# A change to a kernel

A Trainium2 kernel in raw Bass. Each change is traced through the code before it is run; then its result is given, and at the end why.

## The inputs

From the reference program:

~~~python
D_MODEL = 1024
BATCH = 1
SEQ = 256
DEPTH = 2
HEAD_DIM = 64
MIX_WIDTH = D_MODEL
DIFF_WIDTH = MIX_WIDTH // 2
MOBA_WIDTH = MIX_WIDTH - DIFF_WIDTH
DIFF_HEADS = DIFF_WIDTH // (2 * HEAD_DIM)
DIFF_V_DIM = 2 * HEAD_DIM
MOBA_HEADS = MOBA_WIDTH // HEAD_DIM
PROJ_WIDTH = 3 * DIFF_WIDTH + 3 * MOBA_WIDTH
N_BIAS_HEADS = DIFF_HEADS + MOBA_HEADS
D_FF = ((8 * D_MODEL // 3 + 127) // 128) * 128
CONV_WIDTH = 3
DIFF_Q_BLOCK = 128
MOBA_BLOCK = 256
MOBA_TOPK = 3
MOBA_Q_CHUNK = 64
REL_BUCKETS = 32
REL_MAX_EXACT = REL_BUCKETS // 2
REL_MAX_DISTANCE = 1024
NORM_EPS = 1e-6
GRID_W = 64
CTX_LEN = 256
CONV_W = 1024
CONV_K = 3
N_HEADS = 8
N_KV_HEADS = 2
HEAD_DIM_2 = 128
GROUP = N_HEADS // N_KV_HEADS
Q_BLOCK = 128
ROPE_THETA = 10000.0
ROPE_AXIS_DIM = HEAD_DIM_2 // 2
ROPE_PAIRS = ROPE_AXIS_DIM // 2
ATTN_SCALE = HEAD_DIM_2 ** -0.5
GLA_HEADS = 4
GLA_DK = D_MODEL // 2
GLA_DV = D_MODEL
GLA_DKH = GLA_DK // GLA_HEADS
GLA_DVH = GLA_DV // GLA_HEADS
GLA_RANK = 16
def setup_inputs(seed=0):
    out = dict(first_inputs(seed))
    for name, value in second_inputs(seed + 1).items():
        if name != "x":
            out[name + "_2"] = value
    return out
def setup_inputs(seed=0):
    import zlib
    import numpy as np
    out = dict(_drawn_inputs(seed))
    spreads = {}
    factors = {'qk_norm_g': 3.873,
     'diff_subln_g': 4.694,
     'ln_ffn_g': 3.244,
     'conv_b': 3.219,
     'g_post_2': 16.659,
     'q_norm_g_2': 33.803,
     'k_norm_g_2': 30.843,
     'b_decay_fwd_2': 21.482,
     'b_decay_bwd_2': 8.0,
     'gla_norm_g_2': 32.101,
     'b_gate_2': 8.0}
    for name, (base, spread) in spreads.items():
        noise = np.random.default_rng([zlib.crc32(name.encode()), seed]).standard_normal(out[name].shape)
        drawn = base * np.exp(spread * noise) if base else spread * noise
        out[name] = __import__('jax').numpy.asarray(drawn.astype(out[name].dtype))
    for name, factor in factors.items():
        out[name] = (out[name] * factor).astype(out[name].dtype)
    return out
~~~

## The kernel

This version passes the check below. Parts that the changes do not touch are left out, as marked.

~~~python
import concourse.bass as bass
from concourse import mybir
import math
from itertools import chain
import numpy as np
F32 = mybir.dt.float32
F32R = mybir.dt.float32r
U8 = mybir.dt.uint8
I32 = mybir.dt.int32
ALU = mybir.AluOpType
ACT = mybir.ActivationFunctionType
AX = mybir.AxisListType
ADD, SUB, MUL, MAX, MIN = ALU.add, ALU.subtract, ALU.mult, ALU.max, ALU.min
EPS = 1e-6
# ... lines 15 to 49 left out
def V(ap, *dims, off=0):
    return bass.AP(ap.tensor, ap.offset + off, [list(ap.ap[0])] + [list(d) for d in dims])
# ... lines 52 to 56 left out
        self.eng, self.met, self.last = eng, {}, None
        self.counts = isinstance(eng, Counter)
    def tick(self, signal, *names):
        signal.n += signal.step
        for name in names:
            signal.at[name] = signal.n
        self.last = (signal, signal.n)
        return signal.sem, signal.step
    def free(self, bank, name):
        self.last = (bank, bank.at[name])
        return bank.sem, 1
    def wait_ge(self, signal, name):
        value = name if isinstance(name, int) else signal.at.get(name, 1) if self.counts else signal.at[name]
        if self.met.get(id(signal), 0) < value:
            self.met[id(signal)] = value
            self.eng.wait_ge(signal.sem, value)
# ... lines 73 to 105 left out
class Schedule:
# ... lines 107 to 135 left out
    def split_upto(self, n):
        while self.order is not None and self.splits <= n and self.splits < len(self.order):
# ... lines 138 to 141 left out
            if self.order[u][3] == "split":
# ... lines 143 to 152 left out
                self.add("split", u)
            self.splits += 1
    def get_w(self, name, idx, cols=1024, kind="split"):
# ... lines 156 to 296 left out
    def qkv(self, l, made=()):
        pend = None
        for sec in range(6):
            for i, _ in enumerate(self.group_n(("qkv", l, sec), f"w_in{l}", sec, (0, 1), LO4, (f"a{l}",),
                                               made=() if sec else made)):
                if i == 2 and pend is not None:
                    self.qk_turn(l, pend)
# ... lines 304 to 309 left out
                if i == 3:
# ... lines 311 to 314 left out
                    else:
                        pend = sec
                        if sec in (0, 4):
                            self.qk_scale(l, sec)
# ... lines 319 to 322 left out
                if i == 0 and pend in (1, 3):
                    self.qk_scale(l, pend)
                if i == 1 and sec == 5:
                    self.qk_turn(l, pend)
# ... lines 327 to 329 left out
    def qk_scale(self, l, sec):
        self.add("qk_scale", l, sec)
        for t in range(2):
            self.give(("qkv", l, sec, t))
    def qk_turn(self, l, sec):
        for half in range(2):
            n = self.take(LO4, ("qkf", l, sec, half))
            self.add("qk_turn", l, sec, half)
# ... lines 338 to 393 left out
    def begun(self, turned):
# ... lines 395 to 401 left out
        self.add("bias_rows")
# ... lines 403 to 409 left out
    def block1(self, l):
# ... lines 411 to 452 left out
        for j in range(FF_TILES + 2):
# ... lines 454 to 463 left out
            if j == 1 and l == 0:
                self.add("ctx_in")
                self.add("consts")
# ... lines 467 to 728 left out
        last = l == 1
# ... lines 730 to 841 left out
        n = self.take(LOW6, ("gq", 1, 0))
        for kt in range(4):
            next(turned)
            for at in ((0, 2), (2, 4), (4, 5), (5, 6))[kt:kt + 1]:
                self.add("gq_part", 1, 0, u, src, at)
        self.add("gq", 1, 0, u, src, 6)
        self.put_w(u)
        self.give(n)
        self.split_upto(self.gets + 1)
        self.add("stats", "c1")
        self.add("wdec", 1)
    def x_out(self, l, t):
        self.add("x_out", l, t)
        self.give(("w2", l, 1, t))
    def run(self):
        self.ada = self.ada_te()
        self.add("start")
        self.take((7,), ("bias",))
        for l in range(2):
            self.block1(l)
        for l in range(2):
            self.block2(l)
        self.add("finish")
def jobs2(l):
    return [(s, h, t) for s in ((0,) if l else (0, 1)) for h in range(8) for t in range(2)]
SIGNALS = ("mm",
           "hi", "const_act", "norm_act", "qkv_act", "soft_act", "ffn_act", "gla_act", "branch_act", "attn_act",
# ... lines 869 to 875 stand in the diff
    def __init__(self, sb, banks, args, out, sched, signals, reads):
        self.sb, self.banks, self.args, self.out, self.sched = sb, banks, args, out, sched
        self.signals, self.reads, self.marks = signals, reads, {}
    def P(self, name):
        return self.banks[self.sched.use[name][0]]
    def read(self, name):
        return self.reads[self.sched.use[name][0]], name
    def par(self, name, i=0, n=1):
        c = PCOLS[name] + i
        return self.sb["PAR"][:, c:c + n]
    def slot(self, u):
        name, idx, cols, kind = self.sched.order[u]
        raw = self.sb["RAW"][:, u % NR, 0:cols]
        if kind == "raw":
            return raw, None, None, None
        q, eng = self.sched.ready[u]
        return raw, self.sb["SPH"][:, q, 0:cols], self.sb["SPL"][:, q, 0:cols], eng
    def low(self, tag, kt):
        if tag[0] in "af":
            return self.read(("prod", tag, kt))
        pool = tag[0] == "x" or kt % 2
        return self.signals["norm_pool" if pool else "norm_dve"], ("l", tag, kt)
    def mark(self, name, engine, lane):
        self.marks[name, engine] = lane.last
    def past(self, lane, name, engines=("pe", "act", "dve", "pool")):
        for engine in engines:
            signal, value = self.marks.get((name, engine)) or (None, 0)
            if signal:
                lane.wait_ge(signal, value)
    def rows_ready(self, lane, tag, t, half=1):
        s = self.signals
        if tag == "a0":
            lane.wait_ge(s["x_in0"], 32)
            if half:
# ... lines 910 to 933 left out
def tensor_program(pe, k):
    T, sb, sched, s = pe.eng, k.sb, k.sched, k.signals
# ... lines 936 to 939 left out
        before = sched.use[name][2]
# ... lines 941 to 948 left out
    def rows(src, kt):
# ... lines 950 to 953 left out
        if src[0] == "AB":
            _, l, w = src
            pe.wait_ge(s["branch_act"], ("h", l, w, kt))
            pe.wait_ge(s["branch_pool" if low_by_pool(l, w, kt) else "branch_dve"], ("l", l, w, kt))
# ... lines 958 to 1004 left out
    def warm_one(name, n):
        P = bank(name)
        pe.wait_ge(s["const_dve"], "one")
        for _ in range(n):
            T.matmul(P[:, :], V(sb["ONE"][:, 0:1], [0, 128]), V(sb["ONE"][:, 0:1], [0, 512]), start=True, stop=True)
    def prod(tag, kt):
# ... lines 1011 to 1013 left out
        for i, t in enumerate(NORMS[tag]):
# ... lines 1015 to 1019 left out
            if tag[0] == "f":
                pe.wait_ge(s["norm_dve" if i else "norm_act"], ("sc", tag, kt // 4))
                m = turn(P[:, i * 128:(i + 1) * 128], sb["XN1"][:, i, kt * 128:(kt + 1) * 128])
                continue
            pe.wait_ge(s["norm_dve"], ("dg", tag, i))
# ... lines 1025 to 1027 left out
    def ada_mm(g, i, u):
# ... lines 1029 to 1032 left out
        for j in range(2):
            for half in range(2):
                p0, c0 = (2 * j + half) * 32, j * 512 + half * 256
# ... lines 1036 to 1057 left out
    def qk_turn(l, sec, half):
        name = ("qkf", l, sec, half)
        P = bank(name)
        for f in range(2):
            for t in range(2):
                ft = half * 2 + f
# ... lines 1064 to 1067 left out
    def scores(l, u):
        st, fam = u % 8, u // 8
        half, ft = st % 2, st // 2
        P = bank(("sc", l, u))
        q = sb[f"QP{half}"][:, fam * 4 + ft, :]
        kk = sb["QKT"][:, fam * 4 + ft, :]
        pe.wait_ge(s["gla_pool"], ("qp", l, fam * 3, ft // 2))
# ... lines 1075 to 1078 left out
    def turn1(l, u):
        P = bank(("tr", l, u))
        pe.wait_ge(s["soft_dve"], ("pr", l, u))
# ... lines 1082 to 1112 left out
    def down(l, j, u):
        hi, lo = halves(u)
        pe.wait_ge(s["ffn_act"], ("ah", l, j))
        pe.wait_ge(s["ffn_pool"], ("al", l, j))
# ... lines 1117 to 1167 left out
    def gprod(l, st, j):
# ... lines 1169 to 1191 left out
        for a in range(8):
            hd, at = a // 2, a % 2 * 128
            for g in range(128 // n):
# ... lines 1195 to 1198 left out
                elif h < BLOCK:
                    rows = V(GW[:, QB, 0:1], [2 * h, BLOCK // (2 * h)], [(QF - QB) * 1024 + h, 2], [1, h],
# ... lines 1201 to 1229 left out
    def gout(l, st, h):
        P = bank(("go", l, st, h))
        pe.wait_ge(s["gla_pool"], ("at", l, st))
# ... lines 1233 to 1307 left out
    def zc(l, ft):
        nt = 2 if l else 4
        P = bank(("og", l, ft))
        for t in range(nt):
            pe.wait_ge(s["gla_pool"], ("og", l, t))
# ... lines 1313 to 1321 left out
    does = {"gn": gn, "gn_tile": gn_tile, "warm": warm, "warm_one": warm_one, "prod": prod, "ada_mm": ada_mm, "ada_turn": ada_turn, "adv_end": adv_end,
            "bias": bias, "qk_turn": qk_turn, "scores": scores, "turn": turn1, "values": values, "y_turn": y_turn,
# ... lines 1324 to 1327 left out
    for step, *a in sched.steps:
        if step == "mark":
            k.mark(a[0], "pe", pe)
        elif step in does:
            does[step](*a)
# ... lines 1333 to 1337 left out
def norm_before(lane, k, tag):
# ... lines 1339 to 1349 left out
    lane.wait_ge(s["norm_dve"], ("se", p) if p[0] == "a" else ("sc", p, 1) if p[0] == "f" else ("dg", p, 1))
# ... lines 1351 to 1366 left out
def mod_before(lane, k, tag, kt):
# ... lines 1368 to 1373 left out
    elif tag == "c0":
        lane.wait_ge(s["norm_act"], ("sq", tag))
        lane.wait_ge(s["norm_dve"], ("dg", tag, 1))
# ... lines 1377 to 1384 left out
def scalar_program(act, k):
    A, sb, sched, s, par = act.eng, k.sb, k.sched, k.signals, k.par
    mm = s["mm"]
    HH = sb["HTH"]
    R = sb["RR"]
# ... lines 1390 to 1404 left out
    def split(u):
        raw, hi, _, _ = k.slot(u)
        before = sched.slot_before[u]
# ... lines 1408 to 1424 left out
    def stats(tag):
# ... lines 1426 to 1429 left out
        A.activation(junk[:, i, :], sb["XS"][:, t, :], ACT.Square, scale=1.0,
                     accum_out=sb["SS"][:, t:t + 1]).then_inc(*act.tick(s["norm_act"], ("sq", tag)))
    def scale(tag):
        act.wait_ge(s["norm_dve"], ("rs", tag))
        for half in range(2):
            c = slice(half * 512, half * 512 + 512)
            A.activation(sb["XN1"][:, 0, c], sb["XS"][:, 0, c], ACT.Copy, scale=sb["SS"][:, 4:5]).then_inc(
                *act.tick(s["norm_act"], ("sc", tag, half)))
# ... lines 1438 to 1456 left out
    def v_copy(l, sec):
        for t in range(2):
# ... lines 1459 to 1461 left out
            act.wait_ge(s["norm_dve"], ("rs", f"a{l}"))
            A.activation(sb["VN"][:, t, o:o + 512], k.P(name)[:, :], ACT.Copy, scale=sb["SS"][:, 4 + t:5 + t]).then_inc(
                *act.free(*k.read(name)))
    def qk_sums(l, sec):
        for t in range(2):
# ... lines 1467 to 1469 left out
            if sec:
                act.wait_ge(s["qkv_dve"], ("qs", l, {1: 0, 3: 1, 4: 3}[sec], t))
            A.activation(sb["SQ"][:, t, :], k.P(name)[:, :], ACT.Square, scale=1.0).then_inc(
                *act.tick(s["qkv_act"], ("sq", l, sec, t)))
    def qk_turn(l, sec, half):
        name = ("qkf", l, sec, half)
        base = sec // 3 * 4 + half * 2
# ... lines 1477 to 1486 left out
    def scores(l, u):
        LG = sb["E3"][:, u % 4, :]
        act.wait_ge(s["soft_dve"], ("ma", l, u))
        A.activation(LG[:, 0:128], LG[:, 0:128], ACT.Exp, scale=-1.0, bias=R[:, 0, 2 * u:2 * u + 1],
                     accum_out=R[:, 1, 2 * u:2 * u + 1]).then_inc(*act.tick(s["soft_act"]))
        act.wait_ge(*k.read(("sc", l, u)))
        A.activation(LG[:, 128:384], LG[:, 128:384], ACT.Exp, scale=-1.0, bias=R[:, 0, 2 * u + 1:2 * u + 2],
                     accum_out=R[:, 1, 2 * u + 1:2 * u + 2]).then_inc(*act.tick(s["soft_act"], ("ex", l, u)))
    def turn1(l, u):
        name = ("tr", l, u)
        before = prob_slot_before(u)
# ... lines 1498 to 1504 left out
    def y_sq(l, g):
# ... lines 1506 to 1508 left out
        if g:
            act.wait_ge(s["soft_dve"], ("ys", l, 0))
# ... lines 1511 to 1518 left out
    def up(l, j):
        P, C, i = k.P(("up", l, j)), sb["FC"], j % 2
        for side in range(2):
# ... lines 1522 to 1525 left out
            else:
                act.wait_ge(s["ffn_dve"], ("f", l, j - 2))
                act.wait_ge(s["ffn_act"], ("ah", l, j - 2))
                act.wait_ge(s["ffn_pool"], ("al", l, j - 2))
# ... lines 1530 to 1585 left out
    def gq(l, ft, u, src, at=0):
        n = 256 if l else 512
        act.wait_ge(mm, ("gq", l, ft))
        if l:
# ... lines 1590 to 1592 left out
            act.wait_ge(s["norm_dve"], ("dg", "x1", 1))
# ... lines 1594 to 1631 left out
    def gwiden(l, st, j):
# ... lines 1633 to 1638 left out
        A.activation(sb["KC"][:, :, :], V(sb["GW"][:, KF, 0:1], [2 * h, 512 // h], [(KB - KF) * 1024 + h, 2], [1, h]),
# ... lines 1640 to 1672 left out
    def gout2(l, st, h):
        act.wait_ge(mm, ("go", l, st, h))
        A.activation(V(sb["GV"][:, st * 2, h * 256:h * 256 + 1], [1024, 2], [1, 256]),
                     k.P(("go", l, st, h))[:, :].rearrange("p (t n) -> p t n", t=2), ACT.Copy, scale=1.0).then_inc(
            *act.free(*k.read(("go", l, st, h))))
    def gsq(l, st, t):
# ... lines 1679 to 1681 left out
        act.wait_ge(s["gla_pool"], ("at", l, 0))
# ... lines 1683 to 1741 left out
    def gate(l, bi, ft, u):
# ... lines 1743 to 1751 left out
        else:
            act.wait_ge(s["branch_pool"], ("s", l, pbi, pft))
# ... lines 1754 to 1782 left out
    def z(l, w, ft, u):
# ... lines 1784 to 1787 left out
        else:
            act.wait_ge(s["branch_act"], ("h", l, w, ft - 2))
            act.wait_ge(s["branch_pool" if low_by_pool(l, w, ft) else "branch_dve"], ("l", l, w, ft - 2))
# ... lines 1791 to 1806 left out
    def split_s(l, kt):
        NT = 256 if l else 512
        act.wait_ge(s["branch_pool"], ("s", l, 2, kt))
# ... lines 1810 to 1822 left out
    does = {"start": start, "cs": cs, "lam": lam, "split": split, "ada_row": ada_row, "adv_load": adv_load, "stats": stats, "scale": scale,
            "prod": prod, "v_copy": v_copy, "qk_sums": qk_sums, "qk_turn": qk_turn, "scores": scores, "turn": turn1,
# ... lines 1825 to 1830 left out
    for step, *a in sched.steps:
        if step == "mark":
            k.mark(a[0], "act", act)
        elif step in does:
            does[step](*a)
# ... lines 1836 to 1839 left out
def vector_program(dve, k):
    W, sb, sched, s, par = dve.eng, k.sb, k.sched, k.signals, k.par
# ... lines 1842 to 1844 left out
    R, CS, MT = sb["RR"], sb["CS"], sb["MODT"]
    def rsqrt(signal, name, dst, ss, inv, n, eps=()):
        x, y, t = (sb["RS"][:, i, 0:n] for i in range(3))
        c = 0.375
        if not eps:
            W.tensor_scalar(x, ss, inv / c ** 2, EPS / c ** 2, MUL, ADD).then_inc(*dve.tick(signal))
        for i, e in enumerate(eps):
            part = slice(i * n // len(eps), (i + 1) * n // len(eps))
            W.tensor_scalar(x[:, part], ss[:, part], inv / c ** 2, e, MUL, ADD).then_inc(*dve.tick(signal))
        dve.wait_ge(*dve.last)
        W.tensor_scalar(y.bitcast(I32), x.bitcast(I32), -0.5, float(0x5f3759df), MUL, ADD).then_inc(
            *dve.tick(signal))
        dve.wait_ge(*dve.last)
        W.tensor_tensor(t, y, y, MUL).then_inc(*dve.tick(signal))
        dve.wait_ge(*dve.last)
        W.tensor_tensor(t, t, x, MUL).then_inc(*dve.tick(signal))
        dve.wait_ge(*dve.last)
        W.scalar_tensor_tensor(out=t, in0=t, scalar=-10 / 3, in1=t, op0=ADD, op1=MUL).then_inc(*dve.tick(signal))
        dve.wait_ge(*dve.last)
        W.scalar_tensor_tensor(out=y, in0=t, scalar=5.0, in1=y, op0=ADD, op1=MUL).then_inc(*dve.tick(signal))
        dve.wait_ge(*dve.last)
        W.tensor_tensor(t, y, y, MUL).then_inc(*dve.tick(signal))
        dve.wait_ge(*dve.last)
        W.scalar_tensor_tensor(out=t, in0=t, scalar=-0.5 * c ** 2, in1=x, op0=MUL, op1=MUL).then_inc(
            *dve.tick(signal))
        dve.wait_ge(*dve.last)
        W.scalar_tensor_tensor(out=dst, in0=t, scalar=1.5, in1=y, op0=ADD, op1=MUL).then_inc(
            *dve.tick(signal, name))
# ... lines 1873 to 1876 left out
        W.scalar_tensor_tensor(out=CS[:, 1, :], in0=CS[:, 0, :], scalar=1.0, in1=par("c", 0, 16), op0=ADD,
                               op1=MUL).then_inc(*dve.tick(s["const_dve"]))
# ... lines 1879 to 1884 left out
    def picks():
# ... lines 1886 to 1888 left out
        W.tensor_tensor(sb["SEL"][:, :, :], V(I[:, 0:1], [32, 2], [1, 2]), V(I[:, 64:65], [32, 2], [1, 2]),
# ... lines 1890 to 1914 left out
    def split(u):
# ... lines 1916 to 1918 left out
        before = sched.slot_before[u]
# ... lines 1920 to 1927 left out
    def ada_turn(g):
        P = k.P(("ada", g))
        dve.wait_ge(mm, ("ada", g))
        W.tensor_tensor(MT[:, 0, 4 * g:4 * g + 4, :], P[:, 256:264].rearrange("p (j s) -> p j s", j=4),
                        V(par("b_ada", 4 * g, 4), [1, 4], [0, 2]), ADD).then_inc(*dve.free(*k.read(("ada", g))))
        if g == 3:
            for i in range(4):
                dve.wait_ge(*k.read(("ada", i)))
            W.scalar_tensor_tensor(out=sb["GP"][:, 0, :, :], in0=MT[:, 0, 8:16, :], scalar=1.0,
                                   in1=V(par("g_pre", 0, 8), [1, 8], [0, 2]), op0=ADD, op1=MUL).then_inc(
# ... lines 1938 to 1959 left out
                        *dve.tick(s["out_dve"], *name))
    def adv_end(g, st):
        name = ("adv", g, st)
        dve.wait_ge(mm, name)
        W.tensor_reduce(out=V(MT[:, 1, 4 * g:4 * g + 1, st], [2, 4]),
                        in_=k.P(name)[:, :].rearrange("p (a n) -> p a n", a=4), axis=AX.X, op=ADD,
                        negate=None).then_inc(*dve.free(*k.read(name)))
    def adv_fin():
        for g in range(6):
            for st in range(2):
                dve.wait_ge(*k.read(("adv", g, st)))
        W.tensor_tensor(MT[:, 1, :, :], MT[:, 1, :, :], V(par("b_ada", 24, 24), [1, 24], [0, 2]), ADD).then_inc(
            *dve.tick(s["const_dve"]))
        dve.wait_ge(*dve.last)
        W.scalar_tensor_tensor(out=sb["GP"][:, 1, :, :], in0=MT[:, 1, 8:16, :], scalar=1.0,
                               in1=V(par("g_pre", 8, 8), [1, 8], [0, 2]), op0=ADD, op1=MUL).then_inc(
            *dve.tick(s["const_dve"], ("mod", 1)))
    def stats(tag):
        junk, DG, on_act = norm_tiles(sb, tag)
        tiles, i = NORMS[tag], 1 - on_act
        t, t0, n = tiles[i], tiles[0], s["norm_dve"]
        x = sb["XS"][:, t, :]
        k.rows_ready(dve, tag, t)
        norm_before(dve, k, tag)
        W.scalar_tensor_tensor(out=junk[:, i, :], in0=x, scalar=1.0, in1=x, op0=MUL, op1=MUL,
                               accum_out=sb["SS"][:, t:t + 1]).then_inc(*dve.tick(n, ("sq", tag)))
        dve.wait_ge(s["norm_act"], ("sq", tag))
# ... lines 1987 to 1995 stand in the diff
        dve.wait_ge(n, ("rs", tag))
        dve.wait_ge(s["par"], 32)
        for i, t in enumerate(tiles):
            W.tensor_scalar(DG[:, i, :], IDENT, sb["SS"][:, 4 + t:5 + t], None, MUL).then_inc(
                *dve.tick(n, ("dg", tag, i)))
    def prod(tag, kt):
        name = ("prod", tag, kt)
        P = k.P(name)
        if tag[0] in "af":
            oh, ol = normed(sb, tag)
            dve.wait_ge(s["norm_act"], ("h", tag, kt))
            W.scalar_tensor_tensor(out=ol[:, kt, 0:256], in0=P[:, 0:256],
                                   scalar=par("ln_attn" if tag[0] == "a" else "ln_ffn", int(tag[1]) * 8 + kt),
                                   in1=oh[:, kt, 0:256].bitcast(F32), op0=MUL, op1=SUB).then_inc(
                *dve.free(*k.read(name)))
            return
        l, st = int(tag[1]), int(tag[0] == "c")
        w = mod_tile(sb, tag)[:, kt % 2, 0:256]
        o = slice(st * 256, st * 256 + 256)
        if st:
            dve.wait_ge(mm, name)
            mod_before(dve, k, tag, kt)
            W.tensor_scalar(w, P[:, 0:256], sb["GP"][:, l, kt, st:st + 1], MT[:, l, kt, st:st + 1], MUL,
                            ADD).then_inc(*dve.free(*k.read(name)))
            if kt % 2 == 0:
                dve.wait_ge(s["norm_act"], ("h", tag, kt))
                oh, ol = normed(sb, tag)
                W.tensor_tensor(ol[:, kt, o], w, oh[:, kt, o].bitcast(F32), SUB).then_inc(
                    *dve.tick(s["norm_dve"], ("l", tag, kt)))
    def scale(tag):
        dve.wait_ge(s["norm_dve"], ("rs", tag))
        for half in range(2):
            c = slice(half * 512, half * 512 + 512)
            W.tensor_scalar(sb["XN1"][:, 1, c], sb["XS"][:, 1, c], sb["SS"][:, 5:6], None, MUL).then_inc(
                *dve.tick(s["norm_dve"], ("sc", tag, half)))
    def bias_rows():
        dve.wait_ge(mm, ("bias",))
        W.tensor_tensor(sb["RROW"][0:12, :], k.P(("bias",))[0:12, 0:384], sb["MROW"][0:12, 0:384], ADD).then_inc(
            *dve.free(*k.read(("bias",))))
    def qk_sums(l, sec):
        q, QS = s["qkv_dve"], sb["QS"]
        for t in range(2):
            dve.wait_ge(s["qkv_act"], ("sq", l, sec, t))
# ... lines 2039 to 2050 stand in the diff
                k.past(dve, f"qkv{l}")
            else:
                dve.wait_ge(mm, ("qkf", l, {3: 1, 4: 0}[sec], 1))
            W.tensor_tensor(sb["QKN"][:, sec % 2, t, :].rearrange("p (h d) -> p h d", d=64),
                            k.P(name)[:, :].rearrange("p (h d) -> p h d", d=64),
                            V(QS[:, 1, t * 8:t * 8 + 1], [1, 8], [0, 64]), MUL).then_inc(*dve.free(*k.read(name)))
    def scores(l, u):
        LG, fam, st = sb["E3"][:, u % 4, :], u // 8, u % 8
        hb = st // 2 if fam == 0 else 4 + st
        dve.wait_ge(mm, ("sc", l, u))
        dve.wait_ge(s["bias"], 80)
        p = u - 4
        if p < 0:
            k.past(dve, f"attn{l}")
        elif p < 8 and p % 2 == 0:
            dve.wait_ge(s["soft_dve"], ("pr", l, p + 1))
        else:
            dve.wait_ge(mm, ("tr", l, p))
        name = ("sc", l, u)
        for i, c, strip in ((0, slice(0, 128), slice(128, 256)), (1, slice(128, 384), slice(0, 256))):
            W.tensor_tensor_reduce(out=LG[:, c], in0=k.P(name)[:, c], in1=sb["BIAS"][:, hb, strip], scale=-1.0,
                                   scalar=3.0e38, op0=ADD, op1=MIN, accum_out=R[:, 0, 2 * u + i:2 * u + i + 1]).then_inc(
                *(dve.free(*k.read(name)) if i else dve.tick(s["soft_dve"], ("ma", l, u))))
    def probs(l, u):
        v, fam, half = s["soft_dve"], u // 8, u % 2
        LG, o = sb["E3"][:, u % 4, :], 2 * u
        cuts = (slice(0, 128), slice(128, 384))
        dve.wait_ge(s["soft_act"], ("ex", l, u))
        if fam == 1:
            W.reciprocal(R[:, 2, o:o + 2], R[:, 1, o:o + 2]).then_inc(*dve.tick(v, ("pr", l, u)))
            return
        if half == 0:
            return
        W.reciprocal(R[:, 2, o - 2:o + 2], R[:, 1, o - 2:o + 2]).then_inc(*dve.tick(v))
        dve.wait_ge(*dve.last)
        dve.wait_ge(s["const_dve"], ("lamb", l))
        W.scalar_tensor_tensor(out=R[:, 3, o:o + 2], in0=R[:, 2, o:o + 2], scalar=sb["SM"][:, 5:6],
                               in1=R[:, 1, o - 2:o], op0=MUL, op1=MUL).then_inc(*dve.tick(v))
        dve.wait_ge(*dve.last)
        even = sb["E3"][:, (u - 1) % 4, :]
        for i, c in enumerate(cuts):
            W.scalar_tensor_tensor(out=LG[:, c], in0=LG[:, c], scalar=R[:, 3, o + i:o + i + 1], in1=even[:, c],
                                   op0=MUL, op1=ADD).then_inc(*dve.tick(v, *([("pr", l, u)] if i else [])))
        W.tensor_tensor(R[:, 3, o - 2:o], R[:, 2, o - 2:o], R[:, 2, o - 2:o], MUL).then_inc(*dve.tick(v, ("r2", l, u)))
    def y(l, g):
        v, name = s["soft_dve"], ("pv", l, g)
        fam = g // 2
        per, dv = (2, 128) if fam == 0 else (4, 64)
        cb = fam * 512 + (g % 2) * 256
        o = k.P(name)[:, :].rearrange("p (i t d) -> p i t d", i=per, t=2)
        yo = V(sb["YN"][:, 0, cb:cb + 1], [dv, per], [1024, 2], [1, dv])
        if fam == 1:
            dve.wait_ge(mm, ("va", l, 4 * g + 3))
            W.tensor_tensor(yo, o, V(R[:, 2, 8 * g:8 * g + 1], [2, per], [1, 2], [0, dv]), MUL).then_inc(
                *dve.free(*k.read(name)))
            return
# ... lines 2107 to 2122 stand in the diff
        name = ("yT", l, k2)
        oh, ol = HH[:, k2 * 2:k2 * 2 + 2, 256:512], HL[:, k2 * 2:k2 * 2 + 2, 256:512]
        dve.wait_ge(s["qkv_act"], ("y", l, k2))
        dve.wait_ge(s["const_dve"], ("cols", l))
        W.scalar_tensor_tensor(out=ol, in0=k.P(name)[:, :].rearrange("p (f n) -> p f n", f=2),
                               scalar=sb["SM"][:, 8:9] if k2 < 2 else 1.0, in1=oh.bitcast(F32), op0=MUL,
                               op1=SUB).then_inc(*dve.free(*k.read(name)))
    def res1(l, g, t):
        name = ("wo", l, g, t)
        x = sb["XS"][:, t, g * 512:(g + 1) * 512]
        dve.wait_ge(mm, name)
        W.tensor_tensor(x, k.P(name)[:, :], x, ADD).then_inc(*dve.free(*k.read(name)))
    def up(l, j):
        P, C, i, f = k.P(("up", l, j)), sb["FC"], j % 2, s["ffn_dve"]
        for side in range(2):
            ft = side * FF_TILES + j
            w = [par("cw", (l * 3 + q) * 44 + ft) for q in range(2)]
            c, u = C[:, i, side, :], P[:, side * 256:(side + 1) * 256]
            dve.wait_ge(s["ffn_act"], ("c", l, j, 1))
            W.scalar_tensor_tensor(out=c[:, 1:256], in0=u[:, 0:255], scalar=w[1], in1=c[:, 1:256], op0=MUL,
                                   op1=ADD).then_inc(*dve.tick(f))
            dve.wait_ge(*dve.last)
            W.scalar_tensor_tensor(out=c[:, 2:256], in0=u[:, 0:254], scalar=w[0], in1=c[:, 2:256], op0=MUL,
                                   op1=ADD).then_inc(
                *(dve.free(*k.read(("up", l, j))) if side else dve.tick(f, ("cv", l, j))))
        th = sb["FT"][:, i, :]
        dve.wait_ge(s["ffn_act"], ("th", l, j))
        W.scalar_tensor_tensor(out=th, in0=th, scalar=1.0, in1=C[:, i, 0, :], op0=ADD, op1=MUL).then_inc(
# ... lines 2151 to 2153 left out
        W.scalar_tensor_tensor(out=th, in0=th, scalar=0.5, in1=C[:, i, 1, :], op0=MUL, op1=MUL).then_inc(
            *dve.tick(f, ("f", l, j)))
    def rope(l):
# ... lines 2157 to 2160 left out
        for i in range(2):
            W.tensor_tensor(RO[:, i, 0, :, :], RO[:, i, 0, :, :], V(GN[:, i, :], [0, 2], [1, 128]), MUL).then_inc(
                *dve.tick(a))
            for t in range(2):
                for hf in range(2):
                    o = V(RO[:, i, 1, t, hf * 32:hf * 32 + 1], [64, 2], [1, 32])
                    W.tensor_tensor(o, o, V(GN[:, i, (1 - hf) * 32:(1 - hf) * 32 + 1], [64, 2], [1, 32]),
# ... lines 2168 to 2224 left out
    def gwiden(l, st, j):
        GW, ET, g, h = sb["GW"], sb["ET"], s["gla_dve"], 2 ** j
        n, full = 512 // h, gla_full(st, l)
        low, high = V(ET[:, 0, 0:1], [1024, 2], [2, n]), V(ET[:, 0, 0:1], [1024, 2], [2, n], off=1)
# ... lines 2229 to 2232 left out
        if st or j < SPANS - 1:
            a = V(GW[:, KF, 0:1], [(KB - KF) * 1024 + h, 2], [2 * h, n], [1, h])
            W.tensor_tensor(a, a, V(ET[:, 0, 0:1], [1023, 2], [2, n], [0, h], off=1), MUL).then_inc(
                *dve.tick(g, ("WK", l, st, j + 1)))
        if full and (not st or j < SPANS - 1):
            dve.wait_ge(mm, ("gp", l, st, j, level_parts(j)[-1]))
            for d, kind, at in ((0, QF, h), (1, QB, 0)):
                a = V(GW[:, kind, 0:1], [2 * h, n], [1, h], off=at)
                W.tensor_tensor(a, a, V(ET[:, d, 0:1], [2, n], [0, h], off=d), MUL).then_inc(
                    *dve.tick(g, *([("W", l, st, j + 1)] if d else [])))
        if j < SPANS - 1:
            dve.wait_ge(*dve.last)
            W.tensor_tensor(V(ET[:, 0, 0:1], [1024, 2], [1, n]), low, high, MUL).then_inc(*dve.tick(g))
    def keep(l, st, j):
# ... lines 2247 to 2254 left out
        elif j < len(LEVELS):
# ... lines 2256 to 2258 left out
            W.copy_predicated(sb["ATTC"][:, :, :], V(sb["MASK"][:, m:m + 1], [0, 8], [1, BLOCK]), P8).then_inc(
# ... lines 2260 to 2265 left out
    def gnorm(l, st):
# ... lines 2267 to 2269 left out
        if st == 0 and gla_full(1, l):
            dve.wait_ge(s["gla_pool"], ("og", l, 3))
        rsqrt(s["gla_dve"], ("gr", l, st), GSS[:, 1, 0:8], GSS[:, 0, 0:8], 1.0 / 256, 8)
# ... lines 2273 to 2301 left out
        W.scalar_tensor_tensor(out=cv, in0=k.P(name)[:, 0:NT], scalar=0.5, in1=cv, op0=MUL, op1=MUL).then_inc(
            *dve.free(*k.read(name)))
# ... lines 2304 to 2307 left out
        W.scalar_tensor_tensor(out=c, in0=c, scalar=1.0, in1=k.P(name)[:, 0:NT], op0=ADD, op1=MUL).then_inc(
            *dve.free(*k.read(name)))
# ... lines 2310 to 2326 left out
        W.tensor_reduce(out=sb["GSS"][:, 0, t * n:t * n + n],
                        in_=sb["SQ3"][:, 0:n * 128].rearrange("p (h d) -> p h d", d=128), axis=AX.X, op=ADD,
                        negate=None).then_inc(*dve.tick(s["attn_dve"], ("hs", l, which, t)))
    def head_rs(l, which):
        n = 8 if l and which != "kv" else 8 if which == "kv" else 16
        dve.wait_ge(*dve.last)
        rsqrt(s["attn_dve"], ("hr", l, which), sb["GSS"][:, 1, 0:n], sb["GSS"][:, 0, 0:n], 1.0 / 128, n)
    def head_norm(l, which, t):
# ... lines 2335 to 2344 left out
        W.tensor_tensor(q3, k.P(name)[:, 0:n * 128].rearrange("p (h d) -> p h d", d=128),
                        V(sb["GSS"][:, 1, t * n:t * n + 1], [1, n], [0, 128]), MUL).then_inc(
# ... lines 2347 to 2349 left out
        if t >= 2:
            W.tensor_tensor(q3, q3, V(sb["GN"][:, i, :], [0, n], [1, 128]), MUL).then_inc(
                *dve.tick(a, ("hn", l, which, t)))
            return
        for hf in range(2):
            W.tensor_tensor(V(t2[:, hf * 32:hf * 32 + 1], [128, n], [64, 2], [1, 32]),
                            V(qn, [128, n], [64, 2], [1, 32], off=(1 - hf) * 32),
                            V(ro[:, i, 1, t, hf * 32:hf * 32 + 1], [0, n], [64, 2], [1, 32]), MUL).then_inc(
                *dve.tick(a))
        dve.wait_ge(*dve.last)
        W.tensor_tensor(q3, q3, V(ro[:, i, 0, t, 0:1], [0, n], [1, 128]), MUL).then_inc(*dve.tick(a))
# ... lines 2361 to 2374 left out
        W.scalar_tensor_tensor(out=g if bi else sb["S"][:, ft, 0:NT], in0=g, scalar=1.0, in1=k.P(name)[:, 0:NT],
                               op0=ADD, op1=MUL).then_inc(*dve.free(*k.read(name)))
# ... lines 2377 to 2380 left out
        W.tensor_reduce(out=sb["AR"][:, 0, j % 4:j % 4 + 1], in_=k.P(("s2", l, j))[:, 0:nk], axis=AX.X, op=MAX,
                        negate=True).then_inc(*dve.tick(s["attn_dve"], ("mx", l, j)))
# ... lines 2383 to 2394 left out
        W.scalar_tensor_tensor(out=zb, in0=zb, scalar=1.0, in1=k.P(name)[:, 0:NT], op0=ADD, op1=MUL).then_inc(
            *dve.free(*k.read(name)))
# ... lines 2397 to 2402 left out
        W.scalar_tensor_tensor(out=v, in0=v, scalar=0.5, in1=sb["QT"][:, ft, 0:NT], op0=MUL, op1=MUL).then_inc(
            *dve.tick(s["branch_dve"], ("zv", l, ft)))
# ... lines 2405 to 2411 left out
        W.scalar_tensor_tensor(out=v, in0=k.P(("og", l, ft))[:, 0:NT], scalar=par("glag", l * 2 + ft % 2), in1=v,
                               op0=MUL, op1=MUL).then_inc(*dve.free(*k.read(("og", l, ft))))
# ... lines 2414 to 2434 left out
        W.scalar_tensor_tensor(out=HL[:, kt, 0:NT], in0=sb["S"][:, kt, 0:NT], scalar=0.5,
                               in1=HH[:, kt, 0:NT].bitcast(F32), op0=MUL, op1=SUB).then_inc(
            *dve.tick(s["branch_dve"], ("l", l, "s", kt)))
# ... lines 2438 to 2443 left out
    def x_out(l, t):
# ... lines 2445 to 2449 left out
        rsqrt(o, ("xr", l, t), SSO[:, 1, t:t + 1], SSO[:, 0, t:t + 1], 1.0 / 1024, 1)
# ... lines 2451 to 2453 left out
        dve.wait_ge(s["x_back"], 16 * (l + 1))
        W.scalar_tensor_tensor(out=x[:, 512:1024], in0=k.P(name)[:, :], scalar=SSO[:, 1, t:t + 1],
                               in1=GB[:, t // 2, 512:1024], op0=MUL, op1=MUL).then_inc(*dve.free(*k.read(name)))
        W.scalar_tensor_tensor(out=x[:, 0:512], in0=x[:, 0:512], scalar=SSO[:, 1, t:t + 1],
                               in1=sb["AFX"][:, t, 0:512], op0=MUL, op1=ADD).then_inc(*dve.tick(o, ("xa", l, t)))
        dve.wait_ge(*k.read(name))
        W.tensor_tensor(x[:, 512:1024], x[:, 512:1024], sb["AFX"][:, t, 512:1024], ADD).then_inc(
            *dve.tick(o, ("x", l, t)))
    does = {"start": start, "cs": cs, "lam": lam, "split": split, "ada_turn": ada_turn, "adv": adv, "adv_end": adv_end,
            "adv_fin": adv_fin, "stats": stats, "scale": scale, "prod": prod, "bias_rows": bias_rows, "mask": mask, "picks": picks,
            "qk_scale": qk_scale, "qk_sums": qk_sums, "scores": scores,
            "probs": probs, "y": y, "y_turn": y_turn, "res1": res1, "up": up, "rope": rope, "res2": res2,
            "rank": rank, "gdec2": gdec2, "gln": gln, "ginit": ginit, "gwiden": gwiden,
            "keep": keep, "gnorm": gnorm, "ba_x": ba_x, "ba_b": ba_b, "ba_z": ba_z, "split_a": split_a, "head_sum": head_sum,
            "head_rs": head_rs, "head_norm": head_norm, "gate_bias": gate_bias, "branch": branch,
            "scores2": scores2, "probs2": probs2, "z": z, "zb": zb, "zc": zc, "split_z": split_z,
            "gate_col": gate_col, "gate_diag": gate_diag, "split_s": split_s, "x_half": x_half, "x_out": x_out}
    for step, *a in sched.steps:
        if step == "mark":
            k.mark(a[0], "dve", dve)
        elif step in does:
            does[step](*a)
def pool_program(pool, k):
    G, sb, sched, s = pool.eng, k.sb, k.sched, k.signals
    mm = s["mm"]
    HH, HL = sb["HTH"], sb["HTL"]
    def start():
# ... lines 2481 to 2486 stand in the diff
    def qk_turn(l, sec, half):
        if sec % 3:
            return
        base = sec // 3 * 4 + half * 2
        pool.wait_ge(*k.read(("qkf", l, sec, half)))
        k.past(pool, f"qkv{l}", ("pe",))
        G.tensor_copy(sb["QP1"][64:128, base:base + 2, :], sb["QP0"][64:128, base:base + 2, :]).then_inc(
            *pool.tick(s["gla_pool"], ("qm", l, sec, half)))
# ... lines 2495 to 2500 stand in the diff
        G.dma_start(sb["MASKF"][:, 0:len(LEVELS) * BLOCK], k.args["mask"]).then_inc(*pool.tick(s["const"]))
    def ctx_in():
        G.dma_start(sb["XS"][:, 2:4, :], k.args["ctx"][0, :, :].rearrange("(t p) d -> p t d", p=128)).then_inc(
            *pool.tick(s["ctx"]))
    def split(u):
        raw, hi, lo, eng = k.slot(u)
        if eng != "pool":
            return
        before = sched.slot_before[u]
        pool.wait_ge(s[f"raw{u % NR}"], ("u", u))
        pool.wait_ge(s["hi"], ("u", u))
        if before is not None:
            pool.wait_ge(mm, ("w", before))
        G.tensor_tensor(lo, raw, hi.bitcast(F32), SUB).then_inc(*pool.tick(s["lo_pool"], ("u", u)))
    def bias_rows():
        pool.wait_ge(*k.read(("bias",)))
        G.dma_start(k.args["rscr"], V(sb["RROW"][0:12, :], [0, 32], [1, 384])).then_inc(*pool.tick(s["bias"]))
    def bias_back():
        src = k.args["rscr"]
        pool.wait_ge(s["bias"], 16)
        for p in range(0, 128, 32):
            G.dma_start(sb["BIAS"][p:p + 32, :, :],
                        bass.AP(src.tensor, src.offset + 127 - p, [[383, 32], [32 * 384, 12], [1, 256]])
                        ).then_inc(*pool.tick(s["bias"]))
    def prod(tag, kt):
        if tag[0] in "af" or tag[0] == "c" and kt % 2 == 0:
            return
# ... lines 2528 to 2533 left out
        G.tensor_tensor(ol[:, kt, o], w, oh[:, kt, o].bitcast(F32), SUB).then_inc(
            *pool.tick(s["norm_pool"], ("l", tag, kt)))
    def up(l, j):
# ... lines 2537 to 2542 left out
        G.tensor_tensor(sb["AL"][:, i, :], sb["FT"][:, j % 2, :], sb["AH"][:, i, :].bitcast(F32), SUB).then_inc(
            *pool.tick(s["ffn_pool"], ("al", l, j)))
    def keep(l, st, j):
# ... lines 2546 to 2549 left out
        for g in range(BLOCKS):
            c = slice(g * BLOCK, (g + 1) * BLOCK)
            G.tensor_copy(sb["ATT"][c, :, c], sb["ATTC"][c, :, :]).then_inc(
                *pool.tick(s["gla_pool"], *([("at", l, st)] if g == BLOCKS - 1 else [])))
    def gnorm(l, st):
        pool.wait_ge(s["gla_dve"], ("gr", l, st))
        for t in range(2):
            v = V(sb["GV"][:, st * 2 + t, 0:1], [256, 4], [1, 256])
            G.tensor_tensor(v, v, V(sb["GSS"][:, 1, t * 4:t * 4 + 1], [1, 4], [0, 256]), MUL).then_inc(
                *pool.tick(s["gla_pool"], ("og", l, st * 2 + t)))
    def split_low(l, w, kt, v):
        NT = 256 if l else 512
        pool.wait_ge(s["branch_act"], ("h", l, w, kt))
        oh, ol = gated(sb, l)
        G.tensor_tensor(ol[:, kt, 0:NT], v, oh[:, kt, 0:NT].bitcast(F32), SUB).then_inc(
            *pool.tick(s["branch_pool"], ("l", l, w, kt)))
    def split_a(l, kt):
        if kt % 2:
            k.past(pool, f"kv{l}")
            split_low(l, "a", kt, sb["AF"][:, kt, 0:256 if l else 512])
    def split_z(l, w, ft):
        if low_by_pool(l, w, ft):
            split_low(l, w, ft, sb["ZB"][:, 1, 0:256 if l else 512])
    def branch(l, bi, ft, u):
        if bi == 0:
            return
        NT = 256 if l else 512
        S = sb["S"][:, ft, 0:NT]
        pool.wait_ge(*k.read(("br", l, bi, ft)))
        if bi == 1:
            pool.wait_ge(*k.read(("br", l, 0, ft)))
        else:
            pool.wait_ge(s["branch_pool"], ("s", l, 1, ft))
        G.tensor_tensor(S, S, sb["GT"][:, ft % 2, 0:NT], ADD).then_inc(*pool.tick(s["branch_pool"], ("s", l, bi, ft)))
    def x_back(l):
        n = 2 if l else 4
        k.past(pool, f"sum{l}")
# ... lines 2587 to 2593 stand in the diff
        if step == "mark":
            k.mark(a[0], "pool", pool)
        elif step in does:
            does[step](*a)
def sync_program(sp, k):
    D, sb, sched, s = sp.eng, k.sb, k.sched, k.signals
    def start():
        for t in range(2):
            D.dma_start(sb["XS"][:, t, 0:512], k.args["x"][0, t * 128:(t + 1) * 128, 0:512]).then_inc(
                *sp.tick(s["x_in0"]))
    def start2():
        for t in range(2):
            D.dma_start(sb["XS"][:, t, 512:1024], k.args["x"][0, t * 128:(t + 1) * 128, 512:1024]).then_inc(
                *sp.tick(s["x_in1"]))
    def load(u):
        name, idx, cols, kind = sched.order[u]
        p = u - NR
        if p >= 0 and sched.order[p][3] == "raw":
            sp.wait_ge(s["mm"], ("w", p))
        elif p >= 0:
            sp.wait_ge(s["hi"], ("u", p))
            sp.wait_ge(s["lo_" + sched.ready[p][1]], ("u", p))
        D.dma_start(sb["RAW"][:, u % NR, 0:cols], k.args[name][idx, :, 0:cols]).then_inc(
            *sp.tick(s[f"raw{u % NR}"], ("u", u)))
    def finish():
        for t in range(2):
            for half, name in enumerate(("xa", "x")):
                c = slice(half * 512, half * 512 + 512)
# ... lines 2622 to 2626 left out
    does = {"start": start, "start2": start2, "load": load, "finish": finish}
    for step, *a in sched.steps:
        if step in does:
            does[step](*a)
PROGRAMS = (("pe", tensor_program), ("act", scalar_program), ("dve", vector_program), ("pool", pool_program),
            ("sp", sync_program))
def build(nc, args, out):
# ... lines 2634 to 2637 left out
        def put(self, name, off, shape, dt=F32):
            n = int(np.prod(shape[1:])) * (1 if dt == U8 else 4)
            h = nc.alloc_sbuf_tensor_at(name, shape, dt, offset=base + off)
            self.t[name] = h
            return -(-(off + n) // 32) * 32
# ... lines 2643 to 2658 left out
    o = m.put("RS", o, [128, 3, 32])
    o = m.put("SS", o, [128, 8])
# ... lines 2661 to 2713 left out
    m.t["end2"] = max(e, zw)
    qq = m.put("QNB", v, [128, 4, 512])
    m.put("QT2", v + 8192, [128, 512])
    m.put("SQ3", v + 10240, [128, 512])
    m.put("FH", C + 16384, [128, 8, 256], F32R)
    m.put("FL", C + 24576, [128, 8, 256], F32R)
    p = m.put("YN", C + 16384, [128, 2, 1024])
    p = m.put("QKN", p, [128, 2, 2, 512])
    p = m.put("VN", p, [128, 2, 1024])
    qkt_at = p
    p = m.put("QKT", p, [128, 8, 256])
    p = m.put("QP0", p, [128, 8, 256])
    p = m.put("BIAS", p, [128, 12, 256])
    m.put("MASKF", p, [128, 7 * 128])
    p = m.put("E3", p, [128, 4, 384])
    m.put("DG1", p, [128, 2, 128])
    p = m.put("PT3", p, [128, 2, 384])
    p = m.put("XN1", p, [128, 2, 1024])
    p = m.put("SQ", p, [128, 2, 512])
    p = m.put("AROW1", p, [128, 256])
    p = m.put("SQY", p, [128, 512])
    p = m.put("QSY", p, [128, 2, 4])
    p = m.put("QS", p, [128, 2, 16])
    p = m.put("RR", p, [128, 4, 32])
    p = m.put("SM", p, [128, 16])
    p = m.put("LT", p, [128, 64])
    p = m.put("LAMR", p, [128, 512])
# ... lines 2741 to 2746 stand in the diff
    p = m.put("AL", p, [128, 3, 256], F32R)
    p = m.put("QP1", p, [128, 8, 256])
    x1 = m.put("OH", C + 16384, [32, 384])
    x1 = m.put("RB", x1, [32, 12])
    x1 = m.put("MROW", x1, [12, 384])
    x1 = m.put("RROW", x1, [12, 384])
    top = max(p, m.t.pop("end2"))
    assert base + top <= nc.sbuf_usable_end
    sb = m.t
    order = Schedule(None).used
    sched = Schedule(order)
    signals = {n: Signal(nc.alloc_semaphore(n)) for n in SIGNALS}
    signals.update({n: Signal(nc.alloc_semaphore(n), 16) for n in DMAS})
    reads = [Signal(nc.alloc_semaphore(f"read{i}")) for i in range(8)]
    for name, (b, n, _) in sched.use.items():
        reads[b].at[name] = n
    banks = [nc.alloc_psum_tensor(f"pb{i}", [128, 512], F32) for i in range(8)]
    k = Common(sb, banks, args, out, sched, signals, reads)
    for _, program in PROGRAMS:
        program(Lane(Counter()), k)
    for signal in signals.values():
        signal.n = 0
    with nc.Block() as block:
        @block.sync
        def _(eng):
            sync_program(Lane(eng), k)
        @block.scalar
# ... lines 2774 to 2868 left out
~~~

## The check

Each version is built for the chip and then run in the instruction-level simulator with its race detector on. The run must end, and the outputs must be finite and agree with the reference within bounds. A version can fail by a data race, a semaphore race, a deadlock, NaN or inf, wrong values, a read of memory that it has not written, or a refusal by the build. The simulator fills memory that was never written with NaN and refuses most reads of bytes that still belong to an earlier tile.

## Change 1, to the kernel above

~~~diff
--- before.py
+++ after.py
@@ -869,7 +869,7 @@
            "out_act",
            "lo_dve", "const_dve", "norm_dve", "qkv_dve", "soft_dve", "ffn_dve", "gla_dve", "branch_dve", "attn_dve",
            "out_dve",
-           "lo_pool", "norm_pool", "ffn_pool", "gla_pool", "branch_pool")
+           "lo_pool", "norm_pool", "ffn_pool", "gla_pool", "branch_pool", "root_pool")
 DMAS = ("raw0", "raw1", "raw2", "raw3", "raw4", "ada0", "ada1", "ada2", "x_in0", "x_in1", "par", "par2", "strips", "lamr", "const", "ctx", "bias",
         "table", "spill0", "spill1", "wdec", "x_back", "out")
 class Common:
@@ -1987,9 +1987,7 @@
         dve.wait_ge(n, ("sq", tag))
         rsqrt(n, ("rs", tag), sb["SS"][:, 4 + t0:6 + t0], sb["SS"][:, t0:t0 + 2], 1.0 / 1024, 2)
         if tag[0] == "a":
-            c = 0.375
-            W.tensor_scalar(sb["SE"][:, 0:2], sb["SS"][:, t0:t0 + 2], EPS / (1024 * c ** 2), (EPS / c) ** 2, MUL,
-                            ADD).then_inc(*dve.tick(n, ("se", tag)))
+            W.tensor_scalar(sb["SE"][:, 0:2], sb["SS"][:, t0:t0 + 2], EPS / 1024, EPS ** 2, MUL, ADD).then_inc(*dve.tick(n, ("se", tag)))
             return
         if tag[0] == "f":
             return
@@ -2039,12 +2037,8 @@
             W.tensor_reduce(out=QS[:, 0, t * 8:t * 8 + 8], in_=sb["SQ"][:, t, :].rearrange("p (h d) -> p h d", d=64),
                             axis=AX.X, op=ADD, negate=None).then_inc(*dve.tick(q, ("qs", l, sec, t)))
     def qk_scale(l, sec):
-        q, QS = s["qkv_dve"], sb["QS"]
-        dve.wait_ge(q, ("qs", l, sec, 1))
-        dve.wait_ge(s["norm_dve"], ("se", f"a{l}"))
-        rsqrt(q, ("qr", l, sec), QS[:, 1, 0:16], QS[:, 0, 0:16], 1.0 / 64, 16,
-              [sb["SE"][:, t:t + 1] for t in range(2)])
-        dve.wait_ge(q, ("qr", l, sec))
+        QS = sb["QS"]
+        dve.wait_ge(s["root_pool"], ("qr", l, sec))
         for t in range(2):
             name = ("qkv", l, sec, t)
             if sec in (0, 1):
@@ -2107,16 +2101,7 @@
         dve.wait_ge(s["soft_act"], ("yq", l, g))
         W.tensor_reduce(out=sb["QSY"][:, 0, 0:4], in_=sb["SQY"][:, :].rearrange("p (g d) -> p g d", d=128), axis=AX.X,
                         op=ADD, negate=None).then_inc(*dve.tick(v, ("ys", l, g)))
-        dve.wait_ge(v, ("ys", l, g))
-        dve.wait_ge(v, ("r2", l, 4 * g + 3))
-        ss, rs = (sb["QSY"][:, i, 0:4].rearrange("p (i t) -> p i t", t=2) for i in range(2))
-        sums, squares = (V(R[:, i, 8 * g:8 * g + 1], [4, 2], [1, 2]) for i in (2, 3))
-        W.tensor_tensor(ss, ss, squares, MUL).then_inc(*dve.tick(v))
-        dve.wait_ge(*dve.last)
-        rsqrt(v, ("yr", l, g), sb["QSY"][:, 1, 0:4], sb["QSY"][:, 0, 0:4], 1.0 / 128, 4)
-        dve.wait_ge(v, ("yr", l, g))
-        W.tensor_tensor(rs, rs, sums, MUL).then_inc(*dve.tick(v))
-        dve.wait_ge(*dve.last)
+        dve.wait_ge(s["root_pool"], ("yr", l, g))
         W.tensor_tensor(yo, o, V(sb["QSY"][:, 1, 0:1], [2, per], [1, 2], [0, dv]), MUL).then_inc(
             *dve.free(*k.read(name)))
     def y_turn(l, k2):
@@ -2481,6 +2466,7 @@
         for o, i in ((sb["OH"][0:32, 0:384], "onehot"), (sb["RB"][0:32, 0:12], "rel_bias"),
                      (sb["MROW"][0:12, 0:384], "maskrow")):
             G.dma_start(o, k.args[i]).then_inc(*pool.tick(s["strips"]))
+        G.memset(sb["HALF"][:, :], -0.5).then_inc(*pool.tick(s["root_pool"], "half"))
         G.memset(sb["QP1"][0:64, :, :], 0.0).then_inc(*pool.tick(s["gla_pool"]))
         pool.wait_ge(s["raw2"], ("u", 2))
         G.dma_start(sb["LAMR"][:, :], k.args["lamr"]).then_inc(*pool.tick(s["lamr"]))
@@ -2495,6 +2481,33 @@
         pool.wait_ge(s["gla_pool"], ("qm", l, sec, half))
         G.memset(sb["QP0"][64:128, base:base + 2, :], 0.0).then_inc(
             *pool.tick(s["gla_pool"], ("qp", l, sec, half)))
+    def qk_scale(l, sec):
+        QS, x = sb["QS"], sb["RS"][:, 0, 16:32]
+        pool.wait_ge(s["root_pool"], "half")
+        pool.wait_ge(s["qkv_dve"], ("qs", l, sec, 1))
+        pool.wait_ge(s["norm_dve"], ("se", f"a{l}"))
+        for t in range(2):
+            G.tensor_scalar(x[:, t * 8:t * 8 + 8], QS[:, 0, t * 8:t * 8 + 8], 1.0 / 64,
+                            sb["SE"][:, t:t + 1], MUL, ADD).then_inc(*pool.tick(s["root_pool"]))
+        pool.wait_ge(*pool.last)
+        G.tensor_tensor(QS[:, 1, 0:16], x, V(sb["HALF"][:, 0:1], [0, 16]), ALU.pow).then_inc(
+            *pool.tick(s["root_pool"], ("qr", l, sec)))
+    def y(l, g):
+        if g >= 2:
+            return
+        v, r, R = s["soft_dve"], s["root_pool"], sb["RR"]
+        ss, rs = (sb["QSY"][:, i, 0:4].rearrange("p (i t) -> p i t", t=2) for i in range(2))
+        sums, squares = (V(R[:, i, 8 * g:8 * g + 1], [4, 2], [1, 2]) for i in (2, 3))
+        x = sb["RS"][:, 1, 16:20].rearrange("p (i t) -> p i t", t=2)
+        pool.wait_ge(v, ("ys", l, g))
+        pool.wait_ge(v, ("r2", l, 4 * g + 3))
+        G.tensor_tensor(x, ss, squares, MUL).then_inc(*pool.tick(r))
+        pool.wait_ge(*pool.last)
+        G.tensor_scalar(x, x, 1.0 / 128, EPS, MUL, ADD).then_inc(*pool.tick(r))
+        pool.wait_ge(*pool.last)
+        G.tensor_tensor(x, x, V(sb["HALF"][:, 0:1], [0, 2], [0, 2]), ALU.pow).then_inc(*pool.tick(r))
+        pool.wait_ge(*pool.last)
+        G.tensor_tensor(rs, x, sums, MUL).then_inc(*pool.tick(r, ("yr", l, g)))
     def consts():
         k.past(pool, "ffn0")
         G.dma_start(sb["TRI"][:, :], k.args["tri"]).then_inc(*pool.tick(s["const"]))
@@ -2587,7 +2600,7 @@
         spilled(pool, k, l)
         G.dma_start(sb["AFX"][:, 0:n, :], k.args["xscr"][0, 0:n * 128, :].rearrange("(t p) d -> p t d", p=128)
                     ).then_inc(*pool.tick(s["x_back"]))
-    does = {"start": start, "qk_turn": qk_turn, "split": split, "bias_rows": bias_rows, "consts": consts, "ctx_in": ctx_in,
+    does = {"start": start, "qk_turn": qk_turn, "qk_scale": qk_scale, "y": y, "split": split, "bias_rows": bias_rows, "consts": consts, "ctx_in": ctx_in,
             "bias_back": bias_back, "prod": prod, "up": up, "keep": keep, "gnorm": gnorm,
             "split_a": split_a, "split_z": split_z, "branch": branch, "x_back": x_back}
     for step, *a in sched.steps:
@@ -2741,6 +2754,7 @@
     p = m.put("CSP", p, [128, 8, 32])
     p = m.put("SEL", p, [128, 2, 2])
     p = m.put("SE", p, [128, 2])
+    m.put("HALF", p - 8, [128, 1])
     m.put("FT", m.put("FC", qkt_at, [128, 2, 2, 256]), [128, 2, 256])
     p += (128 - base - p) % 512
     p = m.put("AH", p, [128, 3, 256], F32R)
~~~

### Trace

**1. Hunks in order.**
- `SIGNALS` gains `root_pool`, a step-1 semaphore.
- `stats`, for tags beginning with "a", writes `SE[:,0:2]` without the `c` factors, still ticking `norm_dve` `("se", tag)`.
- DVE `qk_scale` drops two waits and the `rsqrt`, and waits for `root_pool` `("qr", l, sec)`.
- DVE `y` drops the square, the rsqrt, the sum multiply and their waits, and waits for `("yr", l, g)`.
- Pool `start` fills `HALF` with -0.5.
- Pool gains `qk_scale` and `y`, using `RS[:,0,16:32]`, `RS[:,1,16:20]`, `QS`, `QSY`, `RR` and `SE`.
- The Pool `does` table gains both.
- `HALF` is placed at `p - 8` after `SE`.

**2. Placement of HALF.** `put` returns `-(-(off + n) // 32) * 32`. `SEL` therefore returns a 32-multiple, call it q. `SE` has n = 2*4 = 8 and covers q..q+7, with return q+32. `HALF` sits at q+24..q+27. It overlaps neither `SE` nor `AH`, which begins at q+32 or later. `p` is unchanged, so the total is too. Is offset q+24 legal? It is a multiple of 4, which the Trainium skill's page on SBUF gives as the fp32 operand rule. Whether `alloc_sbuf_tensor_at` asks for 32-byte offsets is not visible; this stays a small risk.

**3. Who writes HALF first.** `G.memset(sb["HALF"][:, :], -0.5)` ticks `root_pool` to 1 under "half". Pool `qk_scale` opens with `pool.wait_ge(s["root_pool"], "half")`. Pool `y` has no such wait, but every `y(l, g)` follows `qk_scale` on the same queue, and the wait was already met there. Printed overlays `OH`, `RB`, `MROW` and `RROW` lie near C+16384 inside `YN`, far below `SE`. The placements of the second-phase tensors that cover these bytes are left out.

**4. Algebra of qk_scale.** Formerly x' = ss/(64c²) + SS·EPS/(1024c²) + (EPS/c)², and the last Newton step used -0.5·c²·x', so the result was 1/sqrt(c²x') = (ss/64 + SS·EPS/1024 + EPS²)^-0.5. Now `SE` is SS·EPS/1024 + EPS², x = ss/64 + SE, and x is raised to -0.5. The values match. Is another reader of `SE` left with the old scale? Printed lines show only the removed `rsqrt` reading it, so nothing keeps the c factor.

**5. Operands on Pool.** All are SBUF: `QS`, `RS`, `SE`, `HALF`, `QSY`, `RR`. No PSUM operand appears, which matters because GpSimd has no PSUM port. `tensor_scalar` takes an immediate and a `[128,1]` fp32 pointer. Shapes: `qk_scale` t=0 covers x[0:8], t=1 covers x[8:16], and the pow is [128,16] against a step-0 view [128,16]. In `y`, x, ss, squares, sums and rs are all [128,2,2], and the `HALF` view is [0,2],[0,2]. The Trainium skill does not say which engines accept `ALU.pow`; nothing printed shows a refusal for fp32 on Pool. Bases are positive because the additions are positive, so the power gives no NaN.

**6. RS sharing.** DVE `rsqrt` uses `RS[:, i, 0:n]`. Printed n values are 2, 8, 16, 1; the largest is 16, so columns 0..15. Pool uses 16..31 in row 0 and 16..19 in row 1. They are disjoint from DVE and from each other.

**7. qk_scale, first trip (0,0).** DVE reduces t=0 and t=1, with `("qs",0,0,1)` on the second. Pool waits for that and for `("se","a0")`, writes two x halves (`root_pool` 2 and 3), waits for 3, then writes `QS[:,1]` at 4 as `("qr",0,0)`. DVE waits for 4 before reading `QS[:,1]`. The removed waits on `qs` and `se` are now made by Pool, upstream of `qr`.

**8. qk_scale, middle and last.** For sec 1, could DVE `qk_sums` overwrite `QS[:,0]` while Pool still reads sec 0's? `qk_scale(l,0)` is added immediately in section 0, and DVE cannot leave it before `qr`. Section 1's scale comes at i=0 of section 2, section 3's at i=0 of section 4, both before the next set of sums. The opposite hazard is Pool overwriting `QS[:,1]` while DVE reads the previous section's. Pool waits for `qs` of the new section, whose reduce follows those reads on VectorE's queue. The Trainium skill's page on PSUM calls VectorE's queue strict FIFO, and the page on the Vector engine has the next op start after the pipe empties; the later increment therefore implies the earlier reads are finished. For (1,4) nothing changes. `SE` for `a1` is written after DVE has met `qr(0,4)`, so Pool's read is ordered.

**9. y, g=0 and g=1.** For g=0 Pool waits for `ys` and for `("r2",l,3)`. The reciprocals writing `R[:,2]` precede `r2` on the same cumulative `soft_dve`. squares reads `R[:,3]` columns 0,1,4,5, exactly those written as `o-2:o` for u=1 (0:2) and u=3 (4:6). For g=1 the base is 8: columns 8,9,12,13, from u=5 and u=7. Each dependent Pool step has `pool.wait_ge(*pool.last)`, which also covers cross-core staleness. DVE's next reduce into `QSY[:,0]` comes after `yr(l,0)`. Pool's second write to `QSY[:,1]` waits for `ys(l,1)`, issued behind DVE's g=0 read. For g=2,3 Pool returns, and DVE takes its `fam == 1` return.

**10. y values.** Before: (ss·r²/128 + EPS)^-0.5 times sums. After: the same product, `1.0/128, EPS`, pow -0.5, times sums. They agree.

**11. Deadlock.** Both programs walk `sched.steps` in the same order. In the new steps Pool waits on its own earlier ticks and on DVE ticks from earlier steps or from the earlier part of the same `y` step; DVE then waits on Pool in that step. No cycle appears. `r2` for u=4g+3 was already awaited by DVE inside this step, so it precedes it.

**12. Names and marks.** `qr` and `yr` left `qkv_dve` and `soft_dve`; an unseen waiter on either would raise a missing key, but none is printed. `k.mark` stores `lane.last`, so a Pool mark can now hold a `root_pool` value. Compute work before it is covered, whereas an earlier DMA would not be. The visible bias reader carries its own `dve.wait_ge(s["bias"], 80)`. `root_pool` is incremented only by Pool, so no wait can be met by a foreign increment.

**13. Weighing.** No fault follows from printed lines. The riskiest new access is Pool's write of `QS[:,1]` over DVE's last read, closed by `pool.wait_ge(s["qkv_dve"], ("qs", l, sec, 1))` plus VectorE's order. What remains open is legality of `pow` and of the q+24 offset, and unseen overlays. The forecast is a pass, with a build refusal the likeliest alternative.

Verdict before the run: it passes the check (chance of passing: 77 in 100).

### Result

The version was refused by the build.

~~~text
AssertionError: SBUF tensor HALF_142 offset=213848 not aligned to 32
  line 2880, in kernel: build(nc, args, out)
  line 2757, in build: m.put("HALF", p - 8, [128, 1])
  line 2653, in put: h = nc.alloc_sbuf_tensor_at(name, shape, dt, offset=base + off)
~~~

## Trying a fix

Step 2 left this open: `m.put("HALF", p - 8, [128, 1])` gives `HALF` the refused offset 213848, 24 past the 32-byte boundary 213824 where `SE` starts. `HALF` needs its own 32-byte slot; advancing `p` after `SE` gives one inside the padding before `AH`, so no live tile moves.

~~~diff
--- before.py
+++ after.py
@@ -2755,5 +2755,5 @@
     p = m.put("SEL", p, [128, 2, 2])
     p = m.put("SE", p, [128, 2])
-    m.put("HALF", p - 8, [128, 1])
+    p = m.put("HALF", p, [128, 1])
     m.put("FT", m.put("FC", qkt_at, [128, 2, 2, 256]), [128, 2, 256])
     p += (128 - base - p) % 512
~~~

`HALF` now starts at 213856, a multiple of 32, and ends its slot at 213888. The line `p += (128 - base - p) % 512` still reaches 214144, so `AH`, `AL`, `QP1` and the space total stay where they were. The waits in the trace hold. The fault hid three open points: whether Pool accepts `ALU.pow`, an unseen waiter on the moved names, and a left-out overlay that writes these bytes before layer 1. A pass is more likely. Chance of passing: 77 in 100.

The patched version failed with a data race.

~~~text
RaceCondition: Serialization hazard (Pool instruction with Q7 core 0 writing SBUF partitions 64-79 then Pool instruction with Q7 core 4 writing SBUF partitions 64-79): the earlier instruction is Pool instruction #23 and engine Pool is only synchronized with Pool instructions through #22 when the current instruction issues; two Q7 cores both reading, or both writing, the same 16 SBUF partitions at the same time can corrupt data and hang the Pool engine (seen on trn2 hardware). Make the Pool engine wait for the earlier instruction's completion before it issues the current one.
Earlier instruction:
I-10144 :  PL Memset wait:S[gla_pool]>=4 out=[dt.float32@QP0_123_set+131584:[[2048, 64], [1, 512]]] mode=Const constant=0  update:S[gla_pool]++1
Current instruction:
[cut]
~~~

### A second try, on top of the first

The first fault is gone: the build placed `HALF`, and a race it hid now shows. Pool instruction #23, the `G.memset` of `QP0[64:128]` in `qk_turn`, starts at partition 64, so core 0 writes 64-79. Its wait `gla_pool>=4` makes it half 1 of section 0: `start` ticks 1, then each half ticks twice. The current instruction is cut; it is likely the first `G.tensor_scalar` of the added Pool `qk_scale(0, 1)`, whose 128 partitions give 64-79 to core 4. That step follows `qk_turn(0, 0)` and waits for "half", `qs` and `se`, none ordered after the memset. Section 4 behind section 3 has the same gap. A repair must await the memset's tick first. Placed behind the memset, one wait serves both sections and any other next Pool instruction.

~~~diff
--- before.py
+++ after.py
@@ -2482,4 +2482,5 @@
         G.memset(sb["QP0"][64:128, base:base + 2, :], 0.0).then_inc(
             *pool.tick(s["gla_pool"], ("qp", l, sec, half)))
+        pool.wait_ge(*pool.last)
     def qk_scale(l, sec):
         QS, x = sb["QS"], sb["RS"][:, 0, 16:32]
~~~

After `qk_turn`, Pool has met the tick of its last 64-based memset, so no later 128-partition instruction can overlap it on another core. The opposite order is covered: `qk_turn` waits for the `qkf` read, which rests on `QKN` and so on `qr`. The memset needs nothing later, so no deadlock arises, and no tick count or space changes. What remains is a hidden fault in `y`, in the Pool marks, or in a left-out overlay on `HALF`; a pass is likelier. Chance of passing: 80 in 100.

The patched version passed the check.

The run confirms both mends together, though not on a chip. It does not show which current instruction the message meant, for that part is cut; `qk_scale(0, 1)` is inferred from the order of the steps. The patch cures both faults. The wait after half 0's memset is more order than needed: half 1's copy starts at the same partition, and that overlap is given up. Waiting in Pool `qk_scale` would also do. The first fix's "The waits in the trace hold" claims too much: none there ordered the memset before `qk_scale`.

## Why change 1 failed

Two rules decide the case. The first comes from the build's message: the offset of an SBUF tensor that `alloc_sbuf_tensor_at` places, as `put` calls it here, must be a multiple of 32. The Trainium skill's page on SBUF asks for element alignment of an operand, 4 bytes for fp32, which `p - 8` meets. The allocator's rule is stricter. Before the change every printed `put` whose end feeds the next one was safe, because `put` rounds that end up.

The second comes from the race message. In a Pool compute instruction the Q7 cores are counted from the start partition of the operand, so a change of start partition hands the same 16 partitions to another core. Queue order does not hold that core back; where both instructions read, or both write, those partitions, a wait for the earlier instruction's completion or an explicit drain must. Before the change the Pool program had no `qk_scale`: the copy and the memset of `qk_turn` both start at partition 64, and no 128-partition arithmetic of the normalisation followed them on Pool.

On a chip. The build refuses this version, so no program exists and nothing reaches a chip.

The trace in hindsight. Step 2 went wrong. It derived "`HALF` sits at q+24..q+27" correctly, then measured it against the 4-byte operand rule and called the rest "a small risk". An operand rule was allowed to answer for an allocator. The return line of `put`, which rounds every end up to 32, and the `p - 8` that steps back from it gave the reason to ask for 32-byte starts. Step 13 named the offset again as open but still forecast a pass.

The second fault was missed by steps 7, 8 and 9. They followed names and tiles between engines, and step 9 looked at Q7 cores only between the dependent instructions of `y`. No step compared the start partition of the new Pool work with that of the Pool instruction in front of it. The two touch different tiles, so a search for shared bytes does not find this pair. Step 13 then looked for the riskiest access in `QS[:,1]`.

Step 8 also claims too much. It cites the Vector engine page for the next op starting after the pipe empties. That page also says that an op which is not held starts earlier, so the drain is not a general guarantee. No run objected to that order.

To carry over. When a change places an SBUF tensor at a hand-computed offset, such as the padding after a small tensor, reduce base plus offset modulo the alignment that the allocator demands, 32 bytes here. Element alignment of the operand does not answer that check. When a change moves work to Pool, compare its start partition with that of the Pool instructions before and after it, even where they share no tile, and look for a completion wait wherever the starts differ and partitions are shared.
